# A change to a kernel

A Trainium2 kernel in Tile for eight cores. Each change is traced through the code before it is run; then its result is given, and at the end why.

## The inputs

From the reference program:

~~~python
D_MODEL = 1024
BATCH = 1
SEQ = 1024
DEPTH = 1
DEC_BATCH = 1
DEC_SEQ = 512
PAST_LEN = 128
A_HEADS = 8
A_HEAD_DIM = 128
A_WIDTH = A_HEADS * A_HEAD_DIM
B_WIDTH = D_MODEL
CONV_WIDTH = 3
CHUNK = 64
EPS = 1e-6
F_MIN = 1e-20
SPLIT_WIDTHS = (A_WIDTH, A_WIDTH, A_WIDTH, A_WIDTH, A_WIDTH, B_WIDTH, B_WIDTH, B_WIDTH, B_WIDTH, D_MODEL, D_MODEL)
PROJ_WIDTH = sum(SPLIT_WIDTHS)
SPLIT_POINTS = tuple(sum(SPLIT_WIDTHS[:j + 1]) for j in range(len(SPLIT_WIDTHS) - 1))
kernel_name = "hgrn2_shortconv_gated_hybrid_encoder"
_drawn_inputs = setup_float32
def setup_float32(seed: int = 0) -> dict:
    key = jax.random.key(0)
    ks = jax.random.split(key, 14)
    f32 = jnp.float32
    nrm = jax.random.normal
    return {
        "x_prompt": nrm(ks[0], (BATCH, SEQ, D_MODEL), f32),
        "x_sample": nrm(ks[1], (DEC_BATCH, DEC_SEQ, D_MODEL), f32),
        "norm_g": 1.0 + 0.05 * nrm(ks[2], (DEPTH, D_MODEL), f32),
        "w_in": nrm(ks[3], (DEPTH, D_MODEL, PROJ_WIDTH), f32) * (D_MODEL ** -0.5),
        "lb_fwd": 1.0 + 0.1 * nrm(ks[4], (DEPTH, A_WIDTH), f32),
        "lb_bwd": 1.0 + 0.1 * nrm(ks[5], (DEPTH, A_WIDTH), f32),
        "hnorm_g": 1.0 + 0.05 * nrm(ks[6], (DEPTH, A_WIDTH), f32),
        "conv_w": nrm(ks[7], (DEPTH, CONV_WIDTH, B_WIDTH), f32) * (CONV_WIDTH ** -0.5),
        "conv_b": 0.02 * nrm(ks[8], (DEPTH, B_WIDTH), f32),
        "w_a": nrm(ks[9], (DEPTH, A_WIDTH, D_MODEL), f32) * (A_WIDTH ** -0.5),
        "w_b": nrm(ks[10], (DEPTH, B_WIDTH, D_MODEL), f32) * (B_WIDTH ** -0.5),
        "w_o": nrm(ks[11], (DEPTH, D_MODEL, D_MODEL), f32) * (D_MODEL ** -0.5),
        "final_g": 1.0 + 0.05 * nrm(ks[12], (D_MODEL,), f32),
    }
def setup_float32(seed=0):
    import zlib
    import numpy as np
    out = dict(_drawn_inputs(seed))
    spreads = {}
    factors = {'hnorm_g': 3.718, 'conv_b': 8.0}
    for name, (base, spread) in spreads.items():
        noise = np.random.default_rng([zlib.crc32(name.encode()), seed]).standard_normal(out[name].shape)
        drawn = base * np.exp(spread * noise) if base else spread * noise
        out[name] = __import__('jax').numpy.asarray(drawn.astype(out[name].dtype))
    for name, factor in factors.items():
        out[name] = (out[name] * factor).astype(out[name].dtype)
    return out
def setup_inputs():
    return {k: jnp.asarray(v).astype(jnp.bfloat16) for k, v in setup_float32(0).items()}
~~~

## The kernel

This version passes the check below.

~~~python
from contextlib import ExitStack
import ml_dtypes
import numpy as np
import concourse.bass as bass
from concourse import mybir
BF = mybir.dt.bfloat16
F32 = mybir.dt.float32
U8 = mybir.dt.uint8
ACT = mybir.ActivationFunctionType
ALU = mybir.AluOpType
ENG = mybir.EngineType
D = 1024
KT = 8
EPS = 1e-6
F_MIN = 1e-20
LEVELS = (1, 2, 4, 8, 16, 32, 64)
ALL = [list(range(8))]
S_Q, S_FF, S_FB, S_I, S_ZA, S_CB, S_CC, S_CX, S_ZB = range(9)
def input_shard_spec():
    return {}
def _ap(t, off, dims):
    a = t[:]
    return bass.AP(a.tensor, a.offset + off, [list(a.ap[0])] + [list(d) for d in dims])
def kernel(tc, ins, outs):
    nc = tc.nc
    pid = nc.sync.partition_id()
    gpid = nc.gpsimd.partition_id()
    masks_np = np.zeros((128, 5, 128), np.uint8)
    s_i = np.arange(128)[:, None]
    t_i = np.arange(128)[None, :]
    for li, b in enumerate(LEVELS[:5]):
        masks_np[:, li, :] = ((s_i // b) ^ 1) == (t_i // b)
    masks_d = nc.inline_tensor(masks_np, name="lvl_masks")
    ident_d = nc.inline_tensor(np.eye(128, dtype=ml_dtypes.bfloat16), name="ident_c")
    pair_d = nc.inline_tensor(((s_i % 64) == (t_i % 64)).astype(np.float32), name="pair_c")
    groups = [(0, 0), (0, 512), (1, 0)]
    xin = (ins["x_prompt"], ins["x_sample"])
    with ExitStack() as es:
        cp = es.enter_context(tc.sbuf_pool(name="const", bufs=1))
        wp = es.enter_context(tc.sbuf_pool(name="work", bufs=2))
        pp = es.enter_context(tc.psum_pool(name="ps", bufs=2))
        es.enter_context(tc.manual_schedule(engines={ENG.PE, ENG.Pool, ENG.SP}))
        def scr(name):
            return wp.tile([128, 512], BF, name=name, tag="scr", bufs=7)
        def sc_tile(shape):
            return pp.tile(shape, F32, name="sc", bufs=2)
        def after(engine, tile_ap, dep_ap):
            engine.tensor_copy(tile_ap, dep_ap)
        xo_p = cp.tile([128, D], BF, name="xo_p")
        xo_s = cp.tile([64, D], BF, name="xo_s")
        for b in range(2):
            nc.sync.dma_start(out=xo_p[b * 64:(b + 1) * 64], in_=xin[0][0, bass.ds(pid * 64 + b * 512, 64), :])
        nc.sync.dma_start(out=xo_s[:], in_=xin[1][0, bass.ds(pid * 64, 64), :])
        gb = cp.tile([128, D], BF, name="gb")
        nc.scalar.dma_start(out=gb[:], in_=ins["norm_g"][0].unsqueeze(0).to_broadcast([128, D]))
        ident = cp.tile([128, 128], BF, name="ident")
        nc.scalar.dma_start(out=ident[:], in_=ident_d[:, :])
        wv = ins["w_in"][0].rearrange("(k p) (s c) -> p k s c", p=128, s=11)
        w9 = [cp.tile([128, KT, 128], BF, name=f"w9_{s}", tag=f"w9_{s}") for s in range(9)]
        def load_w9(s):
            nc.sync.dma_start(out=w9[s][:], in_=wv[:, :, s, bass.ds(pid * 128, 128)])
        ones = cp.tile([128, 128], BF, name="ones")
        neghalf = cp.tile([128, 4], F32, name="neghalf")
        warm = cp.tile([128, 4], BF, name="warm")
        nc.vector.memset(neghalf[:], -0.5)
        nc.vector.memset(ones[:], 1.0)
        nc.scalar.activation(warm[:], neghalf[:], ACT.Sigmoid)
        w_g = [cp.tile([128, KT, D], BF, name=f"w_g{h}", tag=f"big{h}") for h in range(2)]
        wgv = ins["w_in"][0].rearrange("(k p) c -> p k c", p=128)
        NE = 4
        for h in range(2):
            nc.sync.dma_start(out=w_g[0][:, h * 4:h * 4 + 4, :NE * 128], in_=wgv[:, h * 4:h * 4 + 4, 9 * D:9 * D + NE * 128])
        load_w9(S_Q)
        hme = cp.tile([128, KT, 192], BF, name="hme")
        hT = [cp.tile([128, KT, 512], BF, name=f"hT{g}", tag=f"hT{g}") for g in range(3)]
        own = ((xo_p, 128, 0), (xo_s, 64, 128))
        xn = [wp.tile([128, D], BF, name="xn_p", tag="y1p", bufs=1), wp.tile([128, D], BF, name="xn_s", tag="y1s", bufs=1)]
        for j, (xo, n, off) in enumerate(own):
            ss = wp.tile([128, 1], F32, name="ss", bufs=2)
            junk = wp.tile([128, D], BF, name="junk", bufs=1)
            nc.scalar.activation(junk[:n], xo[:n], ACT.Square, accum_out=ss[:n])
            nc.vector.tensor_tensor(xn[j][:n], xo[:n], gb[:n], ALU.mult)
            ms = wp.tile([128, 1], F32, name="ms", bufs=2)
            nc.vector.tensor_scalar(ms[:n], ss[:n], 1.0 / D, EPS, ALU.mult, ALU.add)
            rs = wp.tile([128, 1], F32, name="rs", bufs=2)
            nc.gpsimd.tensor_tensor(rs[:n], ms[:n], neghalf[:n, 0:1], ALU.pow)
            nc.vector.tensor_scalar(xn[j][:n], xn[j][:n], rs[:n], None, ALU.mult)
            tp = pp.tile([128, KT, n], BF, name="tp", bufs=1) if j == 0 else pp.tile([128, KT, n], BF, name="sc", bufs=2)
            for k in range(KT):
                nc.tensor.transpose(tp[:, k, :], xn[j][:n, k * 128:(k + 1) * 128], ident[:n, :n])
            nc.vector.tensor_copy(hme[:, 0:4, off:off + n], tp[:, 0:4, :])
            nc.scalar.activation(hme[:, 4:8, off:off + n], tp[:, 4:8, :], ACT.Copy)
        after(nc.vector, w9[S_FF][:, 0, 0:1], hme[:, 0, 0:1])
        for s in (S_FF, S_FB, S_I):
            load_w9(s)
        masks = cp.tile([128, 5, 128], U8, name="masks")
        nc.sync.dma_start(out=masks[:], in_=masks_d[:, :, :])
        gates = [cp.tile([128, 16, 128], BF, name="gt_p"), cp.tile([128, 16, 64], BF, name="gt_s")]
        NT = (128, 64)
        OFF = (0, 128)
        def pj(shape):
            return pp.tile(shape, F32, name="pj", bufs=3)
        def u_gate(j, m0, nm):
            ps = pj([128, nm, NT[j]])
            for h in range(nm):
                m = m0 + h
                for k in range(KT):
                    nc.tensor.matmul(ps[:, h, :], w_g[m // 8][:, k, (m % 8) * 128:(m % 8 + 1) * 128],
                                     hme[:, k, OFF[j]:OFF[j] + NT[j]], start=(k == 0), stop=(k == KT - 1))
            nc.scalar.activation(gates[j][:, m0:m0 + nm, :], ps[:], ACT.Sigmoid)
        with tc.collective(replica_groups=ALL, shared_outs=[h[:] for h in hT], sems=3) as cc:
            def bc(g):
                return cc.remote_dma_broadcast_einops(hT[g][:], hme[:, :, g * 64:(g + 1) * 64], remote_sem=cc.sems[g],
                                                      repeat="R p k t -> S p k (R t)")
            i0 = bc(0)
            u_gate(0, 0, 4)
            u_gate(1, 0, 4)
            hold = cp.tile([128, 4], BF, name="hold")
            nc.gpsimd.tensor_copy(hold[:, 0:1], gates[1][:, 0, 0:1])
            i1 = bc(1)
            i2 = bc(2)
            cc.wait_inc(cc.sems[0], i0, acquire=[hT[0][:]])
            cc.wait_inc(cc.sems[1], i1, acquire=[hT[1][:]])
            cc.wait_inc(cc.sems[2], i2, acquire=[hT[2][:]])
        after(nc.vector, w9[S_CX][:, 0, 0:1], hT[0][:, 0, 0:1])
        for s in (S_CX, S_CC, S_CB):
            load_w9(s)
        for h in range(2):
            nc.sync.dma_start(out=w_g[0][:, h * 4:h * 4 + 4, NE * 128:], in_=wgv[:, h * 4:h * 4 + 4, 9 * D + NE * 128:10 * D])
        hg = cp.tile([128, 1], F32, name="hg")
        cw = cp.tile([128, 3], F32, name="cw")
        cb = cp.tile([128, 1], F32, name="cb")
        nc.gpsimd.dma_start(out=cw[:], in_=ins["conv_w"][0].rearrange("t c -> c t")[bass.ds(gpid * 128, 128), :])
        nc.gpsimd.dma_start(out=cb[:], in_=ins["conv_b"][0, bass.ds(gpid * 128, 128)].rearrange("(p o) -> p o", o=1))
        nc.gpsimd.dma_start(out=hg[:], in_=ins["hnorm_g"][0, bass.ds(gpid * 128, 128)].rearrange("(p o) -> p o", o=1))
        for k in range(0, KT, 2):
            nc.sync.dma_start(out=w_g[1][:, k:k + 2], in_=wgv[:, k:k + 2, 10 * D:])
        for s in (S_ZB, S_ZA):
            load_w9(s)
        w_t = {}
        for n in ("w_b", "w_a"):
            w_t[n] = cp.tile([128, KT, D], BF, name=n)
            wd = ins[n][0].rearrange("(k p) c -> p k c", p=128)
            for k in range(0, KT, 2):
                nc.sync.dma_start(out=w_t[n][:, k:k + 2], in_=wd[:, k:k + 2])
        pair = cp.tile([128, 128], F32, name="pair")
        nc.sync.dma_start(out=pair[:], in_=pair_d[:, :])
        xs2 = cp.tile([128, 512], BF, name="xs2")
        for h in range(2):
            nc.sync.dma_start(out=xs2[h * 64:(h + 1) * 64], in_=xin[1][0, bass.ds(pid * 64, 64), h * 512:(h + 1) * 512])
        def proj(g, s):
            ps = pj([128, 512])
            for k in range(KT):
                nc.tensor.matmul(ps[:], w9[s][:, k, :], hT[g][:, k, :], start=(k == 0), stop=(k == KT - 1))
            return ps
        q_sb, Q, K, DL, v_sb, A, Ktok = {}, {}, {}, {}, {}, {}, {}
        def u_q(g):
            q_sb[g] = cp.tile([128, 512], BF, name=f"q{g}")
            nc.scalar.activation(q_sb[g][:], proj(g, S_Q)[:], ACT.Copy, scale=128.0 ** -0.5)
            Q[g] = cp.tile([128, 2, 512], BF, name=f"Q{g}")
            K[g] = cp.tile([128, 2, 512], BF, name=f"K{g}")
            DL[g] = {1: wp.tile([128, 2, 512], F32, name="D_1", bufs=2)}
        def u_f(g, s, di, ki):
            ps = proj(g, s)
            d = DL[g][1][:, di, :]
            nc.scalar.activation(d, ps[:], ACT.Sigmoid)
            nc.scalar.activation(K[g][:, ki, :], ps[:], ACT.Sigmoid, scale=-1.0)
            nc.vector.tensor_scalar(d, d, F_MIN, None, ALU.max)
            nc.vector.tensor_tensor(Q[g][:, di, :], q_sb[g][:], d, ALU.mult)
        kks = {}
        def u_kk(g):
            kks[g] = scr("kk")
            nc.vector.tensor_tensor(kks[g][:], K[g][:, 0, :], K[g][:, 1, :], ALU.add)
            d_next(g, 1)
        def u_v(g):
            u_kk(g)
            ps = pj([128, 4, 128])
            for i in range(4):
                for k in range(KT):
                    nc.tensor.matmul(ps[:, i, :], hT[g][:, k, i * 128:(i + 1) * 128], w9[S_I][:, k, :],
                                     start=(k == 0), stop=(k == KT - 1))
            v_sb[g] = cp.tile([128, 4, 128], BF, name=f"v{g}")
            nc.scalar.activation(v_sb[g][:], ps[:], ACT.Copy)
        cu = [cp.tile([128, 1026], BF, name="cu_p"), cp.tile([128, 514], BF, name="cu_s")]
        for seq, n in ((0, 1024), (1, 512)):
            nc.vector.memset(cu[seq][:, 0:1], 0.0)
            nc.vector.memset(cu[seq][:, n + 1:n + 2], 0.0)
        cx, cv = {}, {}
        ub = cp.tile([128, 8, 192], BF, name="ub")
        ua = [cp.tile([128, 8, 128], BF, name="ua_p"), cp.tile([128, 8, 64], BF, name="ua_s")]
        sza = {}
        def u_cx(g):
            cx[g] = scr("cx")
            nc.scalar.activation(cx[g][:], proj(g, S_CX)[:], ACT.Copy)
        def u_cc(g):
            seq, t0 = groups[g]
            nc.vector.tensor_tensor(cu[seq][:, 1 + t0:513 + t0], proj(g, S_CC)[:], cx[g][:], ALU.mult)
        def u_cb(g):
            seq, t0 = groups[g]
            u = cu[seq]
            t1 = wp.tile([128, 512], F32, name="cv1", bufs=1)
            nc.scalar.activation(t1[:], u[:, t0 + 1:t0 + 513], ACT.Identity, bias=cb[:], scale=cw[:, 1:2])
            nc.vector.scalar_tensor_tensor(t1[:], u[:, t0:t0 + 512], cw[:, 0:1], t1[:], ALU.mult, ALU.add)
            t3 = scr("cv3")
            nc.vector.scalar_tensor_tensor(t3[:], u[:, t0 + 2:t0 + 514], cw[:, 2:3], t1[:], ALU.mult, ALU.add)
            ps = proj(g, S_CB)
            cv[g] = scr("cv4")
            nc.vector.tensor_tensor(cv[g][:], ps[:], t3[:], ALU.mult)
        def u_zb(g):
            ps = proj(g, S_ZB)
            sg = scr("szb")
            nc.scalar.activation(sg[:], ps[:], ACT.Silu)
            r = lambda a: a.rearrange("p (a b) -> p a b", b=64)
            nc.vector.tensor_tensor(ub[:, :, g * 64:(g + 1) * 64], r(cv[g][:]), r(sg[:]), ALU.mult)
        def u_za(g):
            sza[g] = cp.tile([128, 512], BF, name=f"sza{g}")
            nc.scalar.activation(sza[g][:], proj(g, S_ZA)[:], ACT.Silu)
        def t_diag(g):
            kk = kks[g]
            sc = sc_tile([128, 4, 128])
            for c in range(4):
                sl = slice(c * 128, (c + 1) * 128)
                nc.tensor.matmul(sc[:, c, :], kk[:, sl], q_sb[g][:, sl], start=True, stop=True)
            A[g] = cp.tile([128, 4, 128], BF, name=f"A{g}")
            nc.scalar.activation(A[g][:], sc[:], ACT.Copy)
        def d_next(g, b):
            nb = 512 // b
            nxt = wp.tile([128, 2, nb // 2], F32, name=f"D_{2 * b}", bufs=2 if b < 64 else 3)
            v = DL[g][b][:].rearrange("p d (j two) -> p d j two", two=2)
            nc.vector.tensor_tensor(nxt[:], v[:, :, :, 0], v[:, :, :, 1], ALU.mult)
            DL[g][2 * b] = nxt
        def t_level(g, li):
            b = LEVELS[li]
            nb = 512 // b
            sc = sc_tile([128, 4, 128])
            for c in range(4):
                for p in range(2):
                    o = c * 128 + (1 - p) * b
                    nc.tensor.matmul(_ap(sc, o, [[2 * b, 64 // b], [1, b]]), K[g][:, p, c * 128:(c + 1) * 128],
                                     _ap(Q[g], (1 - p) * 512 + o, [[2 * b, 64 // b], [1, b]]), start=True, stop=True)
            dd = [[512 + b, 2], [2 * b, nb // 2], [1, b]]
            qm = _ap(DL[g][b], 1, [[nb - 1, 2], [2, nb // 2], [0, b]])
            km = _ap(DL[g][b], nb + 1, [[-(nb + 1), 2], [2, nb // 2], [0, b]])
            nc.vector.tensor_tensor(_ap(Q[g], 0, dd), _ap(Q[g], 0, dd), qm, ALU.mult)
            nc.gpsimd.tensor_tensor(_ap(K[g], 0, dd), _ap(K[g], 0, dd), km, ALU.mult)
            if b < 64:
                d_next(g, 2 * b)
            if b <= 16:
                nc.vector.copy_predicated(A[g][:], masks[:, li, :].unsqueeze(1).to_broadcast([128, 4, 128]), sc[:])
            else:
                for i in range(128 // b):
                    rows = slice(i * b, (i + 1) * b)
                    cols = slice((i ^ 1) * b, ((i ^ 1) + 1) * b)
                    nc.scalar.activation(A[g][rows, :, cols], sc[rows, :, cols], ACT.Copy)
        def t_ktok(g):
            kt = pp.tile([128, 8, 128], BF, name="tp", bufs=1)
            for p in range(2):
                for c in range(4):
                    nc.tensor.transpose(kt[:, p * 4 + c, :], K[g][:, p, c * 128:(c + 1) * 128], ident[:])
            Ktok[g] = wp.tile([128, 8, 128], BF, name="Ktok", bufs=2)
            nc.scalar.activation(Ktok[g][:], kt[:], ACT.Copy)
        o_ps, S = {}, {}
        def t_av(g):
            o_ps[g] = pp.tile([128, 4, 128], F32, name="o", bufs=2)
            for c in range(4):
                nc.tensor.matmul(o_ps[g][:, c, :], v_sb[g][:, c, :], A[g][:, c, :], start=(c == 0), stop=False,
                                 skip_group_check=True)
        prevS = {}
        def t_state(g, p, first, last):
            t = sc_tile([128, 4, 128])
            order = list(range(4)) if p == 0 else list(range(3, -1, -1))
            if last:
                order_kv = order[:-1]
            else:
                order_kv = order
            for c in order_kv:
                nc.tensor.matmul(t[:, c, :], Ktok[g][:, p * 4 + c, :], v_sb[g][:, c, :], start=True, stop=True)
            if first:
                prevS[p] = None
            for c in order:
                S[g, c, p] = prevS[p]
                if c not in order_kv:
                    break
                new = wp.tile([128, 128], BF, name=f"S{p}", bufs=8)
                if prevS[p] is None:
                    nc.vector.tensor_copy(new[:], t[:, c, :])
                else:
                    nc.vector.scalar_tensor_tensor(new[:], prevS[p][:], DL[g][128][:, 1 - p, c:c + 1], t[:, c, :],
                                                   ALU.mult, ALU.add)
                prevS[p] = new
        def t_inter(g):
            todo = [(c, p) for c in range(4) for p in range(2) if S[g, c, p] is not None]
            for n, (c, p) in enumerate(todo):
                nc.tensor.matmul(o_ps[g][:, c, :], S[g, c, p][:], Q[g][:, 1 - p, c * 128:(c + 1) * 128], start=False,
                                 stop=(n == len(todo) - 1), skip_group_check=True)
        ot, dg = {}, {}
        def t_o1(g):
            o = o_ps[g]
            sq = scr("sq")
            nc.scalar.activation(sq[:], o[:].rearrange("p a b -> p (a b)"), ACT.Square)
            ot[g] = scr("ot")
            nc.vector.scalar_tensor_tensor(ot[g][:], o[:].rearrange("p a b -> p (a b)"), hg[:], sza[g][:], ALU.mult, ALU.mult)
            sqs[g] = sq
        sqs = {}
        def t_ssq(g):
            sq = sqs[g]
            sp = sc_tile([128, 4])
            for c in range(4):
                nc.tensor.matmul(sp[:, c:c + 1], sq[:, c * 128:(c + 1) * 128], ones[:, 0:1], start=True, stop=True)
            ms = wp.tile([128, 4], F32, name="oms")
            nc.vector.tensor_scalar(ms[:], sp[:], 1.0 / 128, EPS, ALU.mult, ALU.add)
            rs = wp.tile([128, 4], F32, name="ors")
            nc.gpsimd.tensor_tensor(rs[:], ms[:], neghalf[:], ALU.pow)
            dg[g] = scr("dg")
            nc.vector.tensor_tensor(dg[g][:].rearrange("p (a b) -> p a b", a=4), ident[:].unsqueeze(1).to_broadcast([128, 4, 128]),
                                    rs[:].unsqueeze(2).to_broadcast([128, 4, 128]), ALU.mult)
        def t_o2(g):
            rb = sc_tile([128, 512])
            nc.tensor.matmul(rb[:], ones[:], dg[g][:], start=True, stop=True)
            dst = ua[0][:, :, g * 64:(g + 1) * 64] if g < 2 else ua[1][:]
            r = lambda a: a.rearrange("p (a b) -> p a b", b=64)
            nc.vector.tensor_tensor(dst, r(ot[g][:]), r(rb[:]), ALU.mult)
        ra = [cp.tile([128, 8, 128], BF, name="ra_p", tag="w9_0"), cp.tile([128, 8, 64], BF, name="ra_s", tag="w9_1")]
        rbp = cp.tile([128, 8, 192], BF, name="rb")
        for f in (u_q, lambda g: u_f(g, S_FF, 1, 0), lambda g: u_f(g, S_FB, 0, 1), u_v):
            f(0)
        P = 2.1
        U = lambda f, g: [(P, lambda: f(g))]
        pr = lambda g: U(u_q, g) + [(P, lambda: u_f(g, S_FF, 1, 0)), (P, lambda: u_f(g, S_FB, 0, 1))] + U(u_v, g)
        cxc = lambda g: U(u_cx, g) + U(u_cc, g)
        units = (pr(1) + cxc(0) + cxc(1) + pr(2) + U(u_cb, 0) + U(u_cb, 1) + cxc(2) + U(u_cb, 2) + U(u_za, 0) + U(u_za, 1)
                 + U(u_zb, 0) + U(u_zb, 1) + U(u_zb, 2) + U(u_za, 2))
        units += [(P / 2, lambda m=m: u_gate(0, m, 2)) for m in (4, 6, 8, 10, 12, 14)]
        sec = es.enter_context(ExitStack())
        box = {}
        def enter():
            box["cc"] = sec.enter_context(tc.collective(replica_groups=ALL, shared_outs=[ra[0][:], ra[1][:], rbp[:]], sems=3))
        def send(dst, src, i):
            cc = box["cc"]
            box[i] = cc.remote_dma_broadcast_einops(dst[:], src[:], remote_sem=cc.sems[i], rearrange="R p S f -> S p R f")
        def arrive(dst, i):
            box["cc"].wait_inc(box["cc"].sems[i], box[i], acquire=[dst[:]])
        clock = [0.0]
        def fill(until):
            while units and clock[0] + units[0][0] / 2 < until:
                c, f = units.pop(0)
                f()
                clock[0] += c
        STEP = 2.25
        now = 0.0
        extra = {
            8: [lambda: t_ktok(0)], 9: [lambda: t_av(0)], 10: [lambda: t_state(0, 0, True, False)],
            16: [lambda: t_ktok(1), enter], 17: [lambda: t_av(1), lambda: t_state(1, 1, True, False)],
            18: [lambda: t_state(1, 0, False, True)], 19: [lambda: t_state(0, 1, False, True)],
            20: [lambda: t_inter(0), lambda: t_o1(0)], 21: [lambda: t_inter(1), lambda: t_o1(1), lambda: t_ssq(0)],
            22: [lambda: t_ssq(1)], 23: [lambda: t_o2(0), lambda: send(rbp, ub, 0)],
        }
        for i in range(24):
            g, l = divmod(i, 8)
            if l == 0:
                t_diag(g)
            else:
                t_level(g, l - 1)
            for f in extra.get(i, ()):
                f()
            now += STEP
            fill(now)
        w_t["w_o"] = [cp.tile([128, 4, D], BF, name=f"w_o{h}", tag=f"hT{h}") for h in range(2)]
        for h in range(2):
            after(nc.gpsimd, w_t["w_o"][h][:, 0, 0:1], ua[0][:, 0, 0:1])
        wod = ins["w_o"][0].rearrange("(k p) c -> p k c", p=128)
        for h in range(2):
            for k in range(0, 4, 2):
                nc.sync.dma_start(out=w_t["w_o"][h][:, k:k + 2], in_=wod[:, h * 4 + k:h * 4 + k + 2])
        fg = cp.tile([128, D], BF, name="fg", tag="w9_5")
        nc.sync.dma_start(out=fg[:], in_=ins["final_g"][:].unsqueeze(0).to_broadcast([128, D]))
        fgs = cp.tile([128, 512], BF, name="fgs", tag="w9_6")
        for h in range(2):
            nc.sync.dma_start(out=fgs[h * 64:(h + 1) * 64],
                              in_=ins["final_g"][h * 512:(h + 1) * 512].unsqueeze(0).to_broadcast([64, 512]))
        tb = [cp.tile([128, KT, 128], BF, name="tb_p", tag="w9_2"), cp.tile([128, KT, 64], BF, name="tb_s", tag="w9_3")]
        mg = [cp.tile([128, KT, 128], BF, name="mg_p", tag="w9_4"), cp.tile([128, KT, 64], BF, name="mg_s", tag="w9_7")]
        def u_pb(j, m0, nm):
            n = NT[j]
            ps = pj([128, nm, n])
            for h in range(nm):
                m = m0 + h
                for k in range(KT):
                    nc.tensor.matmul(ps[:, h, :], w_t["w_b"][:, k, m * 128:(m + 1) * 128], rbp[:, k, OFF[j]:OFF[j] + n],
                                     start=(k == 0), stop=(k == KT - 1))
            nc.vector.tensor_tensor(tb[j][:, m0:m0 + nm, :], ps[:], gates[j][:, 8 + m0:8 + m0 + nm, :], ALU.mult)
        def u_pa(j, m0, nm):
            n = NT[j]
            ps = pj([128, nm, n])
            for h in range(nm):
                m = m0 + h
                for k in range(KT):
                    nc.tensor.matmul(ps[:, h, :], w_t["w_a"][:, k, m * 128:(m + 1) * 128], ra[j][:, k, :],
                                     start=(k == 0), stop=(k == KT - 1))
            t = scr("mt")
            tv = _ap(t, 0, [[n, nm], [1, n]])
            nc.vector.tensor_tensor(tv, ps[:], gates[j][:, m0:m0 + nm, :], ALU.mult)
            nc.vector.tensor_tensor(mg[j][:, m0:m0 + nm, :], tv, tb[j][:, m0:m0 + nm, :], ALU.add)
        wo = lambda k, sl: w_t["w_o"][k // 4][:, k % 4, sl]
        yall = [cp.tile([128, 8, D], BF, name="yall_p", tag="big0"), cp.tile([128, 8, 512], BF, name="yall_s", tag="big1")]
        y = [cp.tile([128, D], BF, name="y_p", tag="w9_8"), cp.tile([128, 512], BF, name="y_s")]
        def more():
            if units:
                units.pop(0)[1]()
        t_ktok(2)
        more()
        t_o2(1)
        send(ra[0], ua[0], 1)
        t_av(2)
        t_state(2, 0, True, True)
        t_state(2, 1, True, True)
        more()
        more()
        t_inter(2)
        t_o1(2)
        more()
        t_ssq(2)
        more()
        more()
        u_gate(1, 4, 4)
        t_o2(2)
        while units:
            more()
        arrive(rbp, 0)
        send(ra[1], ua[1], 2)
        arrive(ra[0], 1)
        u_pb(0, 0, 4)
        u_pb(0, 4, 4)
        u_pa(0, 0, 4)
        u_pa(0, 4, 4)
        arrive(ra[1], 2)
        sec.close()
        y1 = wp.tile([128, D], F32, name="y1p", tag="y1p", bufs=1)
        ssq = wp.tile([128, 2], F32, name="ssq")
        for h in range(2):
            sl = slice(h * 512, (h + 1) * 512)
            ps = pj([128, 512])
            for k in range(KT):
                nc.tensor.matmul(ps[:], mg[0][:, k, :], wo(k, sl), start=(k == 0), stop=(k == KT - 1))
            nc.vector.tensor_tensor(y1[:, sl], ps[:], xo_p[:, sl], ALU.add)
            jk = scr("jk")
            nc.scalar.activation(jk[:], y1[:, sl], ACT.Square, accum_out=ssq[:, h:h + 1])
        st = wp.tile([128, 1], F32, name="st")
        nc.vector.tensor_tensor(st[:], ssq[:, 0:1], ssq[:, 1:2], ALU.add)
        nc.vector.tensor_scalar(st[:], st[:], 1.0 / D, EPS, ALU.mult, ALU.add)
        rs = wp.tile([128, 1], F32, name="yrs")
        nc.gpsimd.tensor_tensor(rs[:], st[:], neghalf[:, 0:1], ALU.pow)
        nc.vector.scalar_tensor_tensor(y[0][:], y1[:], rs[:], fg[:], ALU.mult, ALU.mult)
        with tc.collective(replica_groups=ALL, shared_outs=[yall[0][:], yall[1][:]], sems=2) as cc:
            i0 = cc.remote_dma_broadcast_einops(yall[0][:], y[0][:], remote_sem=cc.sems[0], repeat="R p f -> S p R f")
            u_gate(1, 8, 4)
            u_gate(1, 12, 4)
            u_pb(1, 0, 4)
            u_pb(1, 4, 4)
            u_pa(1, 0, 4)
            u_pa(1, 4, 4)
            ps = pj([128, 512])
            for k in range(KT):
                for h in range(2):
                    nc.tensor.matmul(ps[h * 64:(h + 1) * 64], mg[1][:, k, :], wo(k, slice(h * 512, (h + 1) * 512)),
                                     start=(k == 0), stop=(k == KT - 1))
            y1s = wp.tile([128, 512], F32, name="y1s", tag="y1s", bufs=1)
            nc.vector.tensor_tensor(y1s[:], ps[:], xs2[:], ALU.add)
            ssq = wp.tile([128, 1], F32, name="ssqs")
            jk = scr("jk")
            nc.scalar.activation(jk[:], y1s[:], ACT.Square, accum_out=ssq[:])
            sp = sc_tile([128, 1])
            nc.tensor.matmul(sp[:], pair[:], ssq[:], start=True, stop=True)
            st = wp.tile([128, 1], F32, name="sts")
            nc.vector.tensor_scalar(st[:], sp[:], 1.0 / D, EPS, ALU.mult, ALU.add)
            rs = wp.tile([128, 1], F32, name="yrss")
            nc.gpsimd.tensor_tensor(rs[:], st[:], neghalf[:, 0:1], ALU.pow)
            nc.vector.scalar_tensor_tensor(y[1][:], y1s[:], rs[:], fgs[:], ALU.mult, ALU.mult)
            i1 = cc.remote_dma_broadcast_einops(yall[1][:], y[1][:], remote_sem=cc.sems[1], repeat="R p f -> S p R f")
            cc.wait_inc(cc.sems[0], i0, acquire=[yall[0][:]])
            for b in range(2):
                nc.sync.dma_start(out=outs[0][0, b * 512:(b + 1) * 512].rearrange("(r p) f -> p r f", p=64),
                                  in_=yall[0][b * 64:(b + 1) * 64])
            cc.wait_inc(cc.sems[1], i1, acquire=[yall[1][:]])
            for h in range(2):
                nc.sync.dma_start(out=outs[1][0, :, h * 512:(h + 1) * 512].rearrange("(r p) f -> p r f", p=64),
                                  in_=yall[1][h * 64:(h + 1) * 64])
~~~

## The check

Each version is built for the chip and then run in the instruction-level simulator with its race detector on. The run must end, and the outputs must be finite and agree with the reference within bounds. A version can fail by a data race, a semaphore race, a deadlock, NaN or inf, wrong values, a read of memory that it has not written, or a refusal by the build. The simulator fills memory that was never written with NaN and refuses most reads of bytes that still belong to an earlier tile. Tile gives a tile its slot at its first write; tiles of one tag take their slots in the order in which the code first writes them, while other ready work may be reordered; a deadlock over slots is found when the kernel is built.

## Change 1, to the kernel above

~~~diff
--- before.py
+++ after.py
@@ -330,7 +330,7 @@
         cxc = lambda g: U(u_cx, g) + U(u_cc, g)
         units = (pr(1) + cxc(0) + cxc(1) + pr(2) + U(u_cb, 0) + U(u_cb, 1) + cxc(2) + U(u_cb, 2) + U(u_za, 0) + U(u_za, 1)
                  + U(u_zb, 0) + U(u_zb, 1) + U(u_zb, 2) + U(u_za, 2))
-        units += [(P / 2, lambda m=m: u_gate(0, m, 2)) for m in (4, 6, 8, 10, 12, 14)]
+        late = [(P / 2, lambda m=m: u_gate(0, m, 2)) for m in (4, 6, 8, 10, 12, 14)]
         sec = es.enter_context(ExitStack())
         box = {}
         def enter():
@@ -352,8 +352,8 @@
             8: [lambda: t_ktok(0)], 9: [lambda: t_av(0)], 10: [lambda: t_state(0, 0, True, False)],
             16: [lambda: t_ktok(1), enter], 17: [lambda: t_av(1), lambda: t_state(1, 1, True, False)],
             18: [lambda: t_state(1, 0, False, True)], 19: [lambda: t_state(0, 1, False, True)],
-            20: [lambda: t_inter(0), lambda: t_o1(0)], 21: [lambda: t_inter(1), lambda: t_o1(1), lambda: t_ssq(0)],
-            22: [lambda: t_ssq(1)], 23: [lambda: t_o2(0), lambda: send(rbp, ub, 0)],
+            21: [lambda: t_inter(0), lambda: t_o1(0)], 22: [lambda: t_inter(1), lambda: t_o1(1), lambda: t_ssq(0)],
+            23: [lambda: t_ssq(1), lambda: send(rbp, ub, 0)],
         }
         for i in range(24):
             g, l = divmod(i, 8)
@@ -366,18 +366,20 @@
             now += STEP
             fill(now)
         w_t["w_o"] = [cp.tile([128, 4, D], BF, name=f"w_o{h}", tag=f"hT{h}") for h in range(2)]
-        for h in range(2):
-            after(nc.gpsimd, w_t["w_o"][h][:, 0, 0:1], ua[0][:, 0, 0:1])
-        wod = ins["w_o"][0].rearrange("(k p) c -> p k c", p=128)
-        for h in range(2):
-            for k in range(0, 4, 2):
-                nc.sync.dma_start(out=w_t["w_o"][h][:, k:k + 2], in_=wod[:, h * 4 + k:h * 4 + k + 2])
-        fg = cp.tile([128, D], BF, name="fg", tag="w9_5")
-        nc.sync.dma_start(out=fg[:], in_=ins["final_g"][:].unsqueeze(0).to_broadcast([128, D]))
-        fgs = cp.tile([128, 512], BF, name="fgs", tag="w9_6")
-        for h in range(2):
-            nc.sync.dma_start(out=fgs[h * 64:(h + 1) * 64],
-                              in_=ins["final_g"][h * 512:(h + 1) * 512].unsqueeze(0).to_broadcast([64, 512]))
+        fin = {}
+        def load_wo():
+            for h in range(2):
+                after(nc.gpsimd, w_t["w_o"][h][:, 0, 0:1], ua[0][:, 0, 0:1])
+            wod = ins["w_o"][0].rearrange("(k p) c -> p k c", p=128)
+            for h in range(2):
+                for k in range(0, 4, 2):
+                    nc.sync.dma_start(out=w_t["w_o"][h][:, k:k + 2], in_=wod[:, h * 4 + k:h * 4 + k + 2])
+            fin["fg"] = fg = cp.tile([128, D], BF, name="fg", tag="w9_5")
+            nc.sync.dma_start(out=fg[:], in_=ins["final_g"][:].unsqueeze(0).to_broadcast([128, D]))
+            fin["fgs"] = fgs = cp.tile([128, 512], BF, name="fgs", tag="w9_6")
+            for h in range(2):
+                nc.sync.dma_start(out=fgs[h * 64:(h + 1) * 64],
+                                  in_=ins["final_g"][h * 512:(h + 1) * 512].unsqueeze(0).to_broadcast([64, 512]))
         tb = [cp.tile([128, KT, 128], BF, name="tb_p", tag="w9_2"), cp.tile([128, KT, 64], BF, name="tb_s", tag="w9_3")]
         mg = [cp.tile([128, KT, 128], BF, name="mg_p", tag="w9_4"), cp.tile([128, KT, 64], BF, name="mg_s", tag="w9_7")]
         def u_pb(j, m0, nm):
@@ -404,18 +406,20 @@
         wo = lambda k, sl: w_t["w_o"][k // 4][:, k % 4, sl]
         yall = [cp.tile([128, 8, D], BF, name="yall_p", tag="big0"), cp.tile([128, 8, 512], BF, name="yall_s", tag="big1")]
         y = [cp.tile([128, D], BF, name="y_p", tag="w9_8"), cp.tile([128, 512], BF, name="y_s")]
+        units += late
         def more():
-            if units:
-                units.pop(0)[1]()
+            units.pop(0)[1]()
         t_ktok(2)
         more()
+        t_o2(0)
         t_o2(1)
         send(ra[0], ua[0], 1)
-        t_av(2)
+        load_wo()
         t_state(2, 0, True, True)
         t_state(2, 1, True, True)
         more()
         more()
+        t_av(2)
         t_inter(2)
         t_o1(2)
         more()
@@ -424,8 +428,6 @@
         more()
         u_gate(1, 4, 4)
         t_o2(2)
-        while units:
-            more()
         arrive(rbp, 0)
         send(ra[1], ua[1], 2)
         arrive(ra[0], 1)
@@ -450,7 +452,7 @@
         nc.vector.tensor_scalar(st[:], st[:], 1.0 / D, EPS, ALU.mult, ALU.add)
         rs = wp.tile([128, 1], F32, name="yrs")
         nc.gpsimd.tensor_tensor(rs[:], st[:], neghalf[:, 0:1], ALU.pow)
-        nc.vector.scalar_tensor_tensor(y[0][:], y1[:], rs[:], fg[:], ALU.mult, ALU.mult)
+        nc.vector.scalar_tensor_tensor(y[0][:], y1[:], rs[:], fin["fg"][:], ALU.mult, ALU.mult)
         with tc.collective(replica_groups=ALL, shared_outs=[yall[0][:], yall[1][:]], sems=2) as cc:
             i0 = cc.remote_dma_broadcast_einops(yall[0][:], y[0][:], remote_sem=cc.sems[0], repeat="R p f -> S p R f")
             u_gate(1, 8, 4)
@@ -475,7 +477,7 @@
             nc.vector.tensor_scalar(st[:], sp[:], 1.0 / D, EPS, ALU.mult, ALU.add)
             rs = wp.tile([128, 1], F32, name="yrss")
             nc.gpsimd.tensor_tensor(rs[:], st[:], neghalf[:, 0:1], ALU.pow)
-            nc.vector.scalar_tensor_tensor(y[1][:], y1s[:], rs[:], fgs[:], ALU.mult, ALU.mult)
+            nc.vector.scalar_tensor_tensor(y[1][:], y1s[:], rs[:], fin["fgs"][:], ALU.mult, ALU.mult)
             i1 = cc.remote_dma_broadcast_einops(yall[1][:], y[1][:], remote_sem=cc.sems[1], repeat="R p f -> S p R f")
             cc.wait_inc(cc.sems[0], i0, acquire=[yall[0][:]])
             for b in range(2):
~~~

### Trace

1. Hunks in order.
   - H1: six `u_gate(0, m, 2)` units leave `units` for `late` (tags `pj`, `gates[0]`).
   - H2: `t_inter`, `t_o1`, `t_ssq` of groups 0 and 1 move one step later; `t_o2(0)` leaves the loop; `send(rbp, ub, 0)` stays at 23 (tags `scr`, `sc`, `o`, `oms`, `ors`).
   - H3: the `w_o`, `fg`, `fgs` loads become `load_wo()` (tags `hT0`, `hT1`, `w9_5`, `w9_6`).
   - H4: `units += late`; `more()` loses its guard; `t_o2(0)` goes before `t_o2(1)`; `load_wo()` follows `send(ra[0], ua[0], 1)`; `t_av(2)` goes after both `t_state(2, ...)`.
   - H5: the `while units` drain disappears.
   - H6, H7: the final scalings read `fin["fg"]` and `fin["fgs"]`.

2. Does an unguarded `more()` pop an empty list, or leave gates unwritten? The main list has 4+2+2+4+2+2+1+2+3+1 = 23 units of cost 2.1. Unit n is emitted once 2.1n + 1.05 < 2.25(i+1). Unit 0 goes at i=0; unit 11 (24.15 < 24.75) at i=10; unit 17 (36.75 < 38.25) at i=16; unit 21 (45.15 < 47.25) at i=20. Unit 22 compares 47.25 with 47.25 at i=20, so rounding puts it at i=20 or i=21. The list is empty before i=23 either way. After `units += late` it holds 6. The calls are 1 after `t_ktok(2)`, 2 after the states, 1 after `t_o1(2)` and 2 after `t_ssq(2)`: exactly 6. All of m = 4..15 is therefore emitted before `u_pb(0, 0, 4)`, and removing the drain loses nothing. `units` is local to `kernel`, and the in-place add keeps the list that the closure sees.

3. Are the moved reads preceded by their writers? `t_o1(0)` at 21 needs `sza[0]` (unit 17, i=16); `t_o1(1)` at 22 needs `sza[1]` (unit 18, 38.85 < 40.5, i=17); `t_o1(2)` needs `sza[2]`, unit 22, inside the loop. `send(rbp, ub, 0)` at 23 needs `ub` for all groups; `u_zb(2)` is unit 21, at i=20. `t_inter(0)` needs `S[0, c, 1]`, set at 19, and `t_inter(1)` needs `S[1, c, 0]`, set at 18. All are present.

4. `scr` has 7 slots, and later releases of `ot` and `dg` could starve it. First-write order: kk0 1, kk1 2, cx0 3, cx1 4, kk2 5, cv3/cv4 of group 0 6-7, of group 1 8-9, cx2 10, cv3/cv4 of group 2 11-12, szb0 13, szb1 14, szb2 15 (i=20, now ahead of `sq`), sq0 16, ot0 17, sq1 18, ot1 19, dg0 20, dg1 21, sq2 22, ot2 23, dg2 24.
   - 12 (cv4 of group 2) is last read in `u_zb(2)` at i=20, before 19 is written.
   - 13 and 14 are read in units 19 and 20, before 20 and 21 are written.
   - 15 is read at i=20, before 22 is written; 16 is read by `t_ssq(0)` at 22, before 23 is written.
   - 17 (ot0) is read by `t_o2(0)`, issued before `t_o1(2)`, so before 24 is written.
   - 18 is read in `t_ssq(1)`, before the first `mt` (25) is written; 19 (ot1) is read by `t_o2(1)`, before the next.
   At the peak, sq0, ot0, sq1, ot1, dg0 and dg1 make 6 live tiles. Every awaited reader named here is earlier in the code.

5. `sc` has two PSUM slots. The tail order is level(2,4), level(2,5), sp0, level(2,6), sp1, rb0, rb1, state(2,0), state(2,1), sp2, rb2. sp0 needs level(2,4) read by `copy_predicated`; level(2,6) needs level(2,5) read by the ScalarE copies; sp1 needs sp0 read by the `ms` operation; rb0 needs level(2,6) read; state(2,0) needs rb0 read by the multiply with `ot[0]`. Those readers depend only on earlier work, so no cycle forms. Bank count is untouched: tp 1, pj 3, sc 2, o 2, eight in all.

6. Could in-order TensorE and Pool block one another? At i=22 Pool has the K product, then the pow of group 0, which needs sp0; TensorE issues sp0 before level(2,6). At i=23 Pool has the K product of level 64, then the pow of group 1. The transposes in `t_ktok(2)` need that K product, which precedes the pow; the pow needs sp1, which TensorE issues before `t_ktok(2)`. The waits run forward only.

7. Does `t_av(2)` after the states disturb an accumulation? `o` has two slots; the third tile needs `o_ps[0]` released by `sq` and `ot` of `t_o1(0)` at 21. `t_av(2)` uses `start=(c == 0)`, and the Trainium skill's PSUM page says this clears the written bits of the whole bank, so c = 1..3 overwrite and `t_inter(2)` adds afterwards. The state products go to `sc` banks, and `start=False` in `t_inter(2)` still follows `t_av(2)` on TensorE. The sums are the same.

8. `S0` and `S1` hold 8 each. `S0` is written 4 + 3 + 3 = 10 times; the ninth and tenth need the first two, last read by `t_inter(0)` at 21 (or the chained update). `S1` gets 4 (group 1), 3 (group 0), 3 (group 2); its first two are read by `t_inter(1)` at 22. `Ktok` (2 slots) has the group 0 tile freed by `t_state(0, 1, False, True)` at 19. These all precede the group 2 states.

9. `load_wo`: `w_o` takes over `hT0` and `hT1`, whose last projections are `u_zb(0)` and `u_zb(1)` at i=18 and 19. The Pool copy reads `ua[0][:, 0, 0:1]`, written by `t_o2(0)`, which now comes two calls earlier, so that byte has a writer. If the copy had stayed after the loop it would have read `ua[0]` unwritten; it moved with its producer. `fg` reuses `w9_5` (`S_CB`, last read in `u_cb(2)`), `fgs` reuses `w9_6` (`S_CC`, last read in `u_cc(2)`). Both dictionary entries are filled before the final scalings, and the DMA writes are tracked on the same tiles.

10. Collective order: `enter` at 16, send 0 at 23, send 1 after both `t_o2` halves fill `ua[0]`, then `arrive(rbp, 0)`, send 2, and the remaining arrivals. Each index keeps its own semaphore. The internals of the send are not printed, but its sources are complete before it is traced, and no wait was moved ahead of its send. `ra` still replaces `w9_0` and `w9_1`, whose readers ended with `pr(2)` at i=10.

11. Weighing: no ordering, slot or value fault emerges. The riskiest new access is the Pool copy from `ua[0]` inside `load_wo()`, closed by `t_o2(0)` preceding it; next is the exact six-call `more()` count, closed by 23 units emptying inside the loop. The forecast is a pass, with the unprinted collective internals as remaining doubt.

Verdict before the run: it passes the check (chance of passing: 88 in 100).

### Result

The version passed the check.

## Why change 1 passed

A near version read memory that it had not written, or went out of bounds:

~~~text
concourse.bass_interp.WorkerFailure: Worker process crashed during simulation: 1 (exit code 1), 2 (exit code 1), 4 (exit code 1), 5 (exit code 1), 6 (exit code 1), 8 (exit code 1)
Worker 1 raised RuntimeError: Attempt to read data for sbuf tensor ua_p_311 (id: 52) accessed memory that's uninitialized
(The other workers' errors are in this exception's `raised`, and on stderr.)
~~~

From that version to this one (the hunks that bear on the fault; 2 others are left out):

~~~diff
--- before.py
+++ after.py
@@ -367,16 +367,18 @@
             fill(now)
         w_t["w_o"] = [cp.tile([128, 4, D], BF, name=f"w_o{h}", tag=f"hT{h}") for h in range(2)]
-        for h in range(2):
-            after(nc.gpsimd, w_t["w_o"][h][:, 0, 0:1], ua[0][:, 0, 0:1])
-        wod = ins["w_o"][0].rearrange("(k p) c -> p k c", p=128)
-        for h in range(2):
-            for k in range(0, 4, 2):
-                nc.sync.dma_start(out=w_t["w_o"][h][:, k:k + 2], in_=wod[:, h * 4 + k:h * 4 + k + 2])
-        fg = cp.tile([128, D], BF, name="fg", tag="w9_5")
-        nc.sync.dma_start(out=fg[:], in_=ins["final_g"][:].unsqueeze(0).to_broadcast([128, D]))
-        fgs = cp.tile([128, 512], BF, name="fgs", tag="w9_6")
-        for h in range(2):
-            nc.sync.dma_start(out=fgs[h * 64:(h + 1) * 64],
-                              in_=ins["final_g"][h * 512:(h + 1) * 512].unsqueeze(0).to_broadcast([64, 512]))
+        fin = {}
+        def load_wo():
+            for h in range(2):
+                after(nc.gpsimd, w_t["w_o"][h][:, 0, 0:1], ua[0][:, 0, 0:1])
+            wod = ins["w_o"][0].rearrange("(k p) c -> p k c", p=128)
+            for h in range(2):
+                for k in range(0, 4, 2):
+                    nc.sync.dma_start(out=w_t["w_o"][h][:, k:k + 2], in_=wod[:, h * 4 + k:h * 4 + k + 2])
+            fin["fg"] = fg = cp.tile([128, D], BF, name="fg", tag="w9_5")
+            nc.sync.dma_start(out=fg[:], in_=ins["final_g"][:].unsqueeze(0).to_broadcast([128, D]))
+            fin["fgs"] = fgs = cp.tile([128, 512], BF, name="fgs", tag="w9_6")
+            for h in range(2):
+                nc.sync.dma_start(out=fgs[h * 64:(h + 1) * 64],
+                                  in_=ins["final_g"][h * 512:(h + 1) * 512].unsqueeze(0).to_broadcast([64, 512]))
         tb = [cp.tile([128, KT, 128], BF, name="tb_p", tag="w9_2"), cp.tile([128, KT, 64], BF, name="tb_s", tag="w9_3")]
         mg = [cp.tile([128, KT, 128], BF, name="mg_p", tag="w9_4"), cp.tile([128, KT, 64], BF, name="mg_s", tag="w9_7")]
@@ -413,4 +415,5 @@
         t_o2(1)
         send(ra[0], ua[0], 1)
+        load_wo()
         t_state(2, 0, True, True)
         t_state(2, 1, True, True)
~~~

The weakest place is the Pool copy in `after(nc.gpsimd, w_t["w_o"][h][:, 0, 0:1], ua[0][:, 0, 0:1])`, run for both halves of `w_o`. Its value is thrown away when the DMA fills the tile, but it still reads `ua[0]`. The only writer of those bytes is the `t_o2(0)` multiply into `ua[0][:, :, g * 64:(g + 1) * 64]`.

In the starting kernel `t_o2(0)` ran in the loop at step 23, ahead of the copies. The change moves it behind `t_ktok(2)`. It stays correct because the copies sit in `load_wo()`, called after `t_o2(0)`, `t_o2(1)` and `send(ra[0], ua[0], 1)`. Tile can then make the read wait for the write.

The near version kept the copies straight after the loop. No write to `ua[0]` had been issued by then, so the read had nothing to wait for. Its message names `ua_p_311`, the tile `ua_p`, as uninitialized. The instruction is not named, but it is this copy: the only other printed reader, the send, follows both writers in the near version too, and the hunks above move no other read of `ua[0]`. The deciding rule comes from the code and the message: a copy that reads a tile needs a writer of those bytes earlier in the code's order.

The trace in hindsight. Step 9 decided it: it saw that a copy left after the loop would read `ua[0]` unwritten, which the near version's message confirms.

Three counts are wrong. Step 4: "sq0, ot0, sq1, ot1, dg0 and dg1 make 6 live tiles"; each `dg` is written only after its `sq` was read, so these six never exceed four live at once. Step 9: `t_o2(0)` "now comes two calls earlier"; it is three calls before `load_wo()`. Step 10: readers of `w9_0` and `w9_1` ended "at i=10"; they end at i=7 and i=8, and only the last unit of `pr(2)` is at i=10.

Step 10 rested on unprinted send internals; the pass settles that for the simulator only. A chip run: not run.

To carry over. When a producer is moved later in a Tile kernel, find every read of its output, including dummy copies used only to order a load, and check that each still follows the write in the code.
